# A change to a kernel

A Trainium2 kernel in raw Bass. Each change is traced through the code before it is run; then its result is given, and at the end why.

## The inputs

From the reference program:

~~~python
D_MODEL = 2048
BATCH = 1
SEQ = 512
DEPTH = 1
D_PLE = 256
RMS_EPS = 1e-6
POOL_WINDOWS = (2, 4, 8, 16)
N_POOL_GROUPS = 4
POOL_GROUP_DIM = 128
D_POOL = N_POOL_GROUPS * POOL_GROUP_DIM
N_HEADS = 12
QK_NOPE_DIM = 128
QK_ROPE_DIM = 64
QK_HEAD_DIM = QK_NOPE_DIM + QK_ROPE_DIM
V_HEAD_DIM = 128
Q_LORA_RANK = 512
KV_LORA_RANK = 512
D_ATTN = N_HEADS * V_HEAD_DIM
ROPE_THETA = 10000.0
Q_BLOCK = 128
D_MIX = D_POOL + D_ATTN
D_IN = D_POOL + Q_LORA_RANK + KV_LORA_RANK + QK_ROPE_DIM
PEER_HEADS = 8
PEER_N_KEYS = 128
PEER_N_EXPERTS = PEER_N_KEYS * PEER_N_KEYS
PEER_TOPK = 16
PEER_HALF_DIM = 128
PEER_QUERY_DIM = 2 * PEER_HALF_DIM
PEER_TOKEN_CHUNK = 128
PEER_V_SCALE = 0.5
kernel_name = "hymba_pool_mla_peer_block"
_drawn_inputs = setup_inputs
def setup_inputs(seed: int = 0) -> dict:
    key = jax.random.key(seed)
    ks = jax.random.split(key, 24)
    f32 = jnp.float32
    nrm = lambda k, shape, sc: jax.random.normal(k, shape, f32) * sc
    gain = lambda k, shape: 1.0 + 0.02 * jax.random.normal(k, shape, f32)
    L = DEPTH
    return {
        "x": jax.random.normal(ks[0], (BATCH, SEQ, D_MODEL), f32),
        "p": jax.random.normal(ks[1], (DEPTH, BATCH, SEQ, D_PLE), f32),
        "positions": jnp.broadcast_to(jnp.arange(SEQ, dtype=jnp.int32), (BATCH, SEQ)),
        "mix_norm_g": gain(ks[2], (L, D_MODEL)),
        "w_in": nrm(ks[3], (L, D_MODEL, D_IN), D_MODEL ** -0.5),
        "pool_w": nrm(ks[4], (L, N_POOL_GROUPS, POOL_GROUP_DIM, POOL_GROUP_DIM), POOL_GROUP_DIM ** -0.5),
        "pool_scale": gain(ks[5], (L, D_POOL)),
        "q_norm_g": gain(ks[6], (L, Q_LORA_RANK)),
        "w_uq": nrm(ks[7], (L, Q_LORA_RANK, N_HEADS * QK_HEAD_DIM), Q_LORA_RANK ** -0.5),
        "kv_norm_g": gain(ks[8], (L, KV_LORA_RANK)),
        "w_ukv": nrm(ks[9], (L, KV_LORA_RANK, N_HEADS * (QK_NOPE_DIM + V_HEAD_DIM)), KV_LORA_RANK ** -0.5),
        "w_o": nrm(ks[10], (L, D_MIX, D_MODEL), D_MIX ** -0.5),
        "ffn_norm_g": gain(ks[11], (L, D_MODEL)),
        "peer_wq": nrm(ks[12], (L, D_MODEL, PEER_HEADS * PEER_QUERY_DIM), D_MODEL ** -0.5),
        "peer_sub_keys": nrm(ks[13], (L, PEER_HEADS, 2, PEER_N_KEYS, PEER_HALF_DIM), PEER_HALF_DIM ** -0.5),
        "peer_u": nrm(ks[14], (L, PEER_N_EXPERTS, D_MODEL), D_MODEL ** -0.5),
        "peer_v": nrm(ks[15], (L, PEER_N_EXPERTS, D_MODEL), PEER_V_SCALE),
        "ple_norm_g": gain(ks[16], (L, D_MODEL)),
        "ple_w_gate": nrm(ks[17], (L, D_MODEL, D_MODEL), D_MODEL ** -0.5),
        "ple_w_proj": nrm(ks[18], (L, D_PLE, D_MODEL), D_PLE ** -0.5),
        "final_norm_g": gain(ks[19], (D_MODEL,)),
    }
def setup_inputs(seed=0):
    import zlib
    import numpy as np
    out = dict(_drawn_inputs(seed))
    spreads = {}
    factors = {'pool_scale': 18.488,
     'q_norm_g': 5.738,
     'kv_norm_g': 4.477,
     'ple_norm_g': 64.0,
     'final_norm_g': 8.472,
     'ffn_norm_g': 5.907}
    for name, (base, spread) in spreads.items():
        noise = np.random.default_rng([zlib.crc32(name.encode()), seed]).standard_normal(out[name].shape)
        drawn = base * np.exp(spread * noise) if base else spread * noise
        out[name] = __import__('jax').numpy.asarray(drawn.astype(out[name].dtype))
    for name, factor in factors.items():
        out[name] = (out[name] * factor).astype(out[name].dtype)
    return out
~~~

## The kernel

This version passes the check below. Parts that the changes do not touch are left out, as marked.

~~~python
from contextlib import ExitStack
import concourse.bass as bass
import numpy as np
from concourse import mybir
F32 = mybir.dt.float32
F32R = mybir.dt.float32r
BF16 = mybir.dt.bfloat16
U32 = mybir.dt.uint32
I32 = mybir.dt.int32
ALU = mybir.AluOpType
ACT = mybir.ActivationFunctionType
AX = mybir.AxisListType
P = 128
T = 512
D = 2048
DC = D // P
TC = T // P
EPS = 1e-6
HEADS = 12
LC = 512 // P
QK = 192
SCALE = QK ** -0.5
WINDOWS = (2, 4, 8, 16)
PH = 8
TOPK = 16
NK = 128
HK = PH * TOPK
D_PLE = 256
U_IN = 0
N_IN = 13
U_HEAD = U_IN + N_IN
U_WO = U_HEAD + HEADS
U_WQ = U_WO + DC
U_PEER = U_WQ + 2 * PH
GROUP = 4
N_GROUPS = NK // GROUP
N_PEER = 2 * NK
U_PROJ = U_PEER + N_PEER
U_GATE = U_PROJ + 2
N_UNITS = U_GATE + DC
C_IDENT, C_IOTA, C_MASK, C_DUP = 0, 128, 256, 384
C_GAIN = 512
G_MIX, G_FFN, G_PLE, G_FIN, G_Q, G_KV, G_POOL = (C_GAIN + o for o in (0, 16, 32, 48, 64, 68, 72))
N_GAIN = 76
TB = 32
N_TB = T // TB
OH = 8
def build_block(nc, x_t, p_t, positions, gains, consts, rope_cols, pool_inv, w_in, pool_w, w_head,
                w_o, w_q, keys, u_t, v, w_proj, w_gate, out_t):
    ctx = ExitStack()
    with ctx:
        base = (nc.sbuf_base + 63) // 64 * 64
        g_dram = nc.dram_tensor("gate_matrix", (N_TB, P, NK, TB), F32, kind="Internal").ap()
        def at(name, offset, shape, dtype=F32):
            return nc.alloc_sbuf_tensor_at(name, shape, dtype, offset=base + offset)
        K = 1024
# ... lines 57 to 59 left out
        h_at, one, two, rest = 40 * K, 72 * K, 136 * K, 200 * K
        h = at("h", h_at, [P, DC, T])
        x1_hi = at("x1_hi", one, [P, DC, T], F32R)
        x1_lo = at("x1_lo", one + 32 * K, [P, DC, T], F32R)
        x2_hi = at("x2_hi", two, [P, DC, T], F32R)
        x2_lo = at("x2_lo", two + 32 * K, [P, DC, T], F32R)
# ... lines 66 to 76 left out
        rinv = at("rinv", rest + 3 * K, [P, T])
# ... lines 78 to 120 left out
        hk_t = [at(f"hk_t{i}", one + 2 * K * i, [P, T]) for i in range(3)]
        one_i = [at(f"one_i{i}", one + (6 + 4 * i) * K, [P, OH, NK]) for i in range(2)]
        one_g = [at(f"one_g{i}", one + (14 + 4 * i) * K, [P, OH, NK]) for i in range(2)]
        one_j = [at(f"one_j{i}", one + (22 + 4 * i) * K, [P, OH, NK]) for i in range(2)]
        g_blk = [at(f"g_blk{i}", one + (30 + 16 * i) * K, [P, NK, TB]) for i in range(2)]
        a_hi = [at(f"a_hi{i}", one + 2 * K * i, [P, T], F32R) for i in range(5)]
        a_lo = [at(f"a_lo{i}", one + (10 + 2 * i) * K, [P, T], F32R) for i in range(5)]
        g_tile = [at(f"g_tile{i}", one + (20 + 8 * i) * K, [P, N_TB, GROUP, TB]) for i in range(2)]
        h_s = at("h_s", one + 36 * K, [P, T])
        h_g = at("h_g", one + 38 * K, [P, T])
        h_a = at("h_a", one + 40 * K, [P, T])
        pt = at("pt", one + 44 * K, [P, 2, T])
# ... lines 133 to 138 left out
        bank = [ctx.enter_context(nc.psum_tensor(f"bank{i}", [P, T], F32)) for i in range(8)]
        def sem(name):
            return ctx.enter_context(nc.semaphore(name))
# ... lines 142 to 144 left out
        weights_used = sem("weights_used")
# ... lines 146 to 150 left out
        x1_ready = sem("x1_ready")
# ... lines 152 to 194 left out
        picked_ready = sem("picked_ready")
        gate_in = sem("gate_in")
        gate_exp = sem("gate_exp")
        hk_turned = sem("hk_turned")
        hk_ready = sem("hk_ready")
        oh_i = sem("oh_i")
        oh_g = sem("oh_g")
        oh_j = sem("oh_j")
        g_done = sem("g_done")
        g_out = sem("g_out")
        g_stored = [sem(f"g_stored{i}") for i in range(2)]
        g_in = [sem(f"g_in{i}") for i in range(2)]
        e_scaled, e_gelu, e_gated, e_hi, e_ready = (
            sem(f"e_{n}") for n in ("scaled", "gelu", "gated", "hi", "ready"))
# ... lines 209 to 212 left out
        x3_hi_ready, x3_ready, h3_sq = (sem(f"x3_{n}") for n in ("hi", "ready", "sq"))
# ... lines 214 to 218 left out
        PER_TOPK = 20
        ROPE_STEPS = 11
        ACC = DC + 1
        def a_slot(m, par):
            return m if m or not par else GROUP
        def chunk(tensor, n):
            if isinstance(n, int):
                return tensor[:, n, :]
            return tensor[:, bass.ds(n, 1), :].rearrange("p a t -> p (a t)")
        def peer_unit(g, k):
            return U_PEER + 1 + 8 * g + k
        def peer_slot(k):
            return (U_PEER + 1 + k) % 2
        block = ctx.enter_context(nc.Block())
        @block.sync
        def _(sp):
            def load_unit(u, halves):
                for s in range(2):
                    if not isinstance(u, int) or u > 0:
                        sp.wait_ge(lo_ready, 2 * u - 1 + s)
                    dst, src = halves(s)
                    sp.dma_start(dst, src).then_inc(raw_loaded[s], 16)
            def packed(w, n):
                return lambda s: (raw[s][:, :, :], w[n, :, 8 * s:8 * s + 8, :])
            def v_part(g, quarter):
                vr = v.rearrange("(g m e) (q c) -> g q e m c", g=N_GROUPS, m=GROUP, q=4)
                return lambda s: (raw[s][:, :, :].rearrange("p (m c) e -> p m (c e)", m=2),
                                  vr[g, quarter, :, 2 * s:2 * s + 2, :])
# ... lines 247 to 269 left out
            load_unit(U_WQ, packed(w_q, 0))
            sp.wait_ge(weights_used, U_WQ)
            sp.dma_start(k_all[:, :, :], keys).then_inc(keys_in, 16)
            with sp.Fori(1, 2 * PH) as n:
                load_unit(n + U_WQ, packed(w_q, n))
            load_unit(U_PEER, packed(u_t, 0))
            load_unit(U_PEER + 1, packed(u_t, 1))
            with sp.Fori(0, N_TB // 2) as b2:
                for s in range(2):
                    sp.wait_ge(g_out, (TB // OH) * 2 * (2 * b2 + s + 1))
                    sp.dma_start(g_dram[2 * b2 + s], g_blk[s][:, :, :]).then_inc(g_stored[s], 16)
            for s in range(2):
                sp.wait_ge(g_stored[s], 16 * (N_TB // 2))
            def load_g(g, par):
                sp.dma_start(g_tile[par][:, :, :, :],
                             g_dram[:, :, bass.ds(g * GROUP, GROUP), :].rearrange("b j i t -> j b i t")
                             ).then_inc(g_in[par], 16)
            def peer_group(g, par, first=False, last=False):
                for m in range(1, GROUP):
                    if not (first and m == 1):
                        load_unit(peer_unit(g, m - 1), packed(u_t, g * GROUP + m))
                if not last:
                    if not first:
                        sp.wait_ge(e_gated, GROUP * g)
                    load_g(g + 1, 1 - par)
                    load_unit(peer_unit(g, 3), packed(u_t, (g + 1) * GROUP))
                for q in range(4):
                    load_unit(peer_unit(g, 4 + q - (1 if last else 0)), v_part(g, q))
            load_g(0, 0)
            sp.dma_start(pt[:, :, :], p_t).then_inc(p_in, 16)
            peer_group(0, 0, first=True)
# ... lines 301 to 315 left out
        def _(pe):
# ... lines 317 to 319 left out
                return pe.matmul(out, w_lo[slot][:, blk, :], m_hi, start=False, stop=last)
            def half_in(u, s):
                pe.wait_ge(lo_ready, 2 * u + 1 + s)
            def unit(u, slot, out, x_hi, x_lo):
                for b in range(16):
                    if b % 8 == 0:
                        half_in(u, b // 8)
                    mm = passes(out[:, :], b, slot, x_hi[:, b, :], x_lo[:, b, :], b == 0, b == 15)
                mm.then_inc(weights_used, 1)
            def in_unit(u, slot):
                if not isinstance(u, int) or u >= 2:
                    pe.wait_ge(in_out, u - 1)
                unit(u, slot, bank[slot], x1_hi, x1_lo)
            pe.wait_ge(x1_ready, DC)
            in_unit(0, 0)
            pe.wait_ge(pool_step, DC - 1)
            pe.matmul(bank[7][:, :], ones[:, :], x_acc[:, :], start=True, stop=True).then_inc(stat_sum, 1)
            with pe.Fori(0, 2) as i:
# ... lines 338 to 440 left out
            def key_scores(n, k):
                pe.wait_ge(q_ready, n + 1)
                for t in range(TC):
                    mm = pe.matmul(bank[2 + k][:, t * P:(t + 1) * P], q_f[k][:, t * P:(t + 1) * P],
                                   chunk(k_all, n), start=True, stop=True)
                mm.then_inc(s_done, 1)
# ... lines 447 to 450 left out
            unit(U_WQ + 1, (U_WQ + 1) % 2, bank[1], x2_hi, x2_lo)
            pe.wait_ge(keys_in, 16)
            key_scores(0, 0)
            def query_head(hd):
                for k in range(2):
                    n = 2 * hd + k
                    pe.wait_ge(q_ready, n - 1)
                    unit(n + U_WQ, (U_WQ + k) % 2, bank[k], x2_hi, x2_lo)
                    if not isinstance(n, int) or n > 2:
                        pe.wait_ge(s_ready, n - 2)
                    key_scores(n - 1, (k + 1) % 2)
            query_head(1)
            with pe.Fori(2, PH) as hd:
                query_head(hd)
            pe.wait_ge(s_ready, 2 * PH - 2)
            key_scores(2 * PH - 1, 1)
            pe.wait_ge(topk_step, PER_TOPK * PH)
            pe.wait_ge(s_ready, 2 * PH)
            for i in range(3):
                for t in range(TC):
                    mm = pe.transpose(bank[2 + i][:, t * P:(t + 1) * P],
                                      sel[i][:, t, :, :].rearrange("p h k -> p (h k)"), ident[:, :])
                mm.then_inc(hk_turned, 1)
            def g_group(q, s, first=False):
                pe.wait_ge(oh_g, q + 1)
                pe.wait_ge(oh_j, q + 1)
                for half in range(2):
                    out = bank[6 + half]
                    if not first:
                        pe.wait_ge(g_out, 2 * q - 1 + half)
                    for t in range(4):
                        o = 4 * half + t
                        mm = pe.matmul(out[:, t * P:(t + 1) * P], one_j[s][:, o, :], one_g[s][:, o, :],
                                       start=True, stop=True)
                    mm.then_inc(g_done, 1)
            g_group(0, 0, first=True)
            g_group(1, 1)
            with pe.Fori(1, T // OH // 2) as q2:
                for s in range(2):
                    g_group(2 * q2 + s, s)
            def first_product(j, u, slot, b, first=False):
                if not first:
                    pe.wait_ge(e_scaled, j - 1)
                unit(u, slot, bank[b], x2_hi, x2_lo)
            def second_product(g, par, q, u, slot, first=False):
                if q == 0:
                    pe.wait_ge(e_ready, GROUP * g + GROUP)
                half_in(u, 0)
                half_in(u, 1)
                for c in range(4):
                    if not (first and q == 0):
                        pe.wait_ge(v_added, 16 * g + 4 * q - 3 + c)
                    for m in range(GROUP):
                        a = a_slot(m, par)
                        mm = passes(bank[2 + c][:, :], 4 * m + c, slot, a_hi[a][:, :], a_lo[a][:, :],
                                    m == 0, m == GROUP - 1)
                    mm.then_inc(v_done if c < 3 else weights_used, 1)
            def peer_group(g, par, first=False, last=False):
                for m in range(1, GROUP):
                    first_product(g * GROUP + m, peer_unit(g, m - 1), peer_slot(m - 1), m % 2, first and m == 1)
                if not last:
                    first_product((g + 1) * GROUP, peer_unit(g, 3), peer_slot(3), 0)
                for q in range(4):
                    k = 4 + q - (1 if last else 0)
                    second_product(g, par, q, peer_unit(g, k), peer_slot(k), first)
            first_product(0, U_PEER, U_PEER % 2, 0, first=True)
            peer_group(0, 0, first=True)
            peer_group(1, 1)
            with pe.Fori(1, N_GROUPS // 2 - 1) as g2:
# ... lines 520 to 547 left out
        def _(act):
            def hi(u, slot, halves=(0, 1)):
                for s in halves:
                    act.wait_ge(raw_loaded[s], 16 * u + 16)
                    if s == 0 and not (isinstance(u, int) and u < 2):
                        act.wait_ge(weights_used, u - 1)
                    act.activation(w_hi[slot][:, 8 * s:8 * s + 8, :], raw[s][:, :, :], ACT.Copy)\
                       .then_inc(hi_ready, 1)
            def alone():
                act.wait_ge(small_in, 16)
# ... lines 558 to 651 left out
            def score_out(n, k):
                act.wait_ge(s_done, n + 1)
                act.activation(s_f[k][:, :, :].rearrange("p t n -> p (t n)"), bank[2 + k][:, :], ACT.Copy)\
                   .then_inc(s_ready, 1)
            def gates(hd):
                act.wait_ge(gate_in, hd + 1)
                act.activation(b_exp[:, :, :], b_exp[:, :, :], ACT.Exp).then_inc(gate_exp, 1)
            hi(U_WQ + 1, (U_WQ + 1) % 2)
            std(3, rinv)
            hi(U_WQ + 2, (U_WQ + 2) % 2)
            score_out(0, 0)
            with act.Fori(1, PH) as i:
                hi(2 * i + U_WQ + 1, (U_WQ + 1) % 2)
                score_out(2 * i - 1, 1)
                hi(2 * i + U_WQ + 2, (U_WQ + 2) % 2)
                gates(i - 1)
                score_out(2 * i, 0)
            score_out(2 * PH - 1, 1)
            gates(PH - 1)
            for i in range(3):
                act.wait_ge(hk_turned, i + 1)
                act.activation(hk_t[i][:, :], bank[2 + i][:, :], ACT.Copy).then_inc(hk_ready, 1)
            def g_evict(blk2, s, q):
                for half in range(2):
                    act.wait_ge(g_done, 2 * ((TB // OH) * (2 * blk2 + s) + q) + half + 1)
                    t0 = OH * q + 4 * half
                    act.activation(g_blk[s][:, :, t0:t0 + 4].rearrange("p i t -> p t i"),
                                   bank[6 + half][:, :].rearrange("p (t i) -> p t i", i=NK), ACT.Copy)\
                       .then_inc(g_out, 1)
            for s in range(2):
                for q in range(TB // OH):
                    g_evict(0, s, q)
            with act.Fori(1, N_TB // 2) as b2:
                for s in range(2):
                    act.wait_ge(g_stored[s], 16 * b2)
                    for q in range(TB // OH):
                        g_evict(b2, s, q)
            def activate(j, a):
                act.wait_ge(e_scaled, j + 1)
                act.activation(h_g[:, :], h_s[:, :], ACT.Gelu_apprx_tanh).then_inc(e_gelu, 1)
                act.wait_ge(e_gated, j + 1)
                act.activation(a_hi[a][:, :], h_a[:, :], ACT.Copy).then_inc(e_hi, 1)
# ... lines 694 to 698 left out
                    act.wait_ge(acc_step, ACC + c)
                act.activation(bank[6 + c % 2][:, :], h[:, c, :], ACT.Square).then_inc(h3_sq, 1)
            def peer_group(g, par, last=False):
                for m in range(1, GROUP):
                    hi(peer_unit(g, m), peer_slot(m))
                    activate(g * GROUP + m, a_slot(m, par))
                if not last:
                    hi(peer_unit(g, 4), peer_slot(4))
                    activate((g + 1) * GROUP, a_slot(0, 1 - par))
                for q in range(4):
                    k = 5 + q - (1 if last else 0)
                    hi(peer_unit(g, k), peer_slot(k))
                    if last:
                        for c in range(4 * q, 4 * q + 4):
                            third_hi(c)
            for s in range(2):
                act.wait_ge(g_stored[s], 16 * (N_TB // 2))
            act.wait_ge(p_in, 16)
            for c in range(2):
                act.activation(pt_hi[:, c, :], pt[:, c, :], ACT.Copy).then_inc(p_hi, 1)
            hi(U_PEER + 1, peer_slot(0))
            activate(0, a_slot(0, 0))
            with act.Fori(0, N_GROUPS // 2 - 1) as g2:
                peer_group(2 * g2, 0)
# ... lines 723 to 751 left out
        def _(dve):
            def lo(u, slot, halves=(0, 1)):
                for s in halves:
                    dve.wait_ge(hi_ready, 2 * u + s + 1)
                    dve.tensor_tensor(w_lo[slot][:, 8 * s:8 * s + 8, :], raw[s][:, :, :],
                                      w_hi[slot][:, 8 * s:8 * s + 8, :].bitcast(F32), ALU.subtract)\
                       .then_inc(lo_ready, 1)
# ... lines 759 to 902 left out
            def step_by_step(done):
                k = [0]
                def step(ins, max_next=False):
                    k[0] += 1
                    ins.then_inc(topk_step, 1)
                    if max_next:
                        before_max(topk_step, done + k[0])
                    else:
                        dve.wait_ge(topk_step, done + k[0])
                return step, k
            def query_out(n, k):
                dve.wait_ge(weights_used, n + U_WQ + 1)
                dve.tensor_tensor(q_f[k][:, :], bank[k][:, :], rinv[:, :], ALU.mult).then_inc(q_ready, 1)
            LOWEST = -3.0e38
            def top16(step, values, index, src, cut, n):
# ... lines 918 to 930 left out
            def half_topk(step, n, p):
                before_max(s_ready, n + 1)
                top16(step, t_v[p], t_i[p], s_f[p], s_cut, NK)
                step(dve.tensor_copy(t_if[p][:, :, :], t_i[p][:, :, :]))
            def pair_topk(step, hd):
                step(dve.tensor_tensor(cand[:, :, :, :],
                                       t_v[0][:, :, :].unsqueeze(3).to_broadcast([P, TC, TOPK, TOPK]),
                                       t_v[1][:, :, :].unsqueeze(2).to_broadcast([P, TC, TOPK, TOPK]), ALU.add),
                     max_next=True)
                top16(step, b_v, b_pos, cand[:, :, :, :].rearrange("p t a b -> p t (a b)"), cand_cut, TOPK * TOPK)
                dve.tensor_tensor(b_exp[:, :, :], b_v[:, :, :], b_v[:, :, 0:1].to_broadcast([P, TC, TOPK]),
                                  ALU.subtract).then_inc(gate_in, 1)
                flat = b_pos[:, :, :].rearrange("p t k -> p (t k)")
                dve.tensor_scalar(pos_hl[0][:, :], flat, 4, None, ALU.logical_shift_right)
# ... lines 945 to 960 left out
                    ins = dve.tensor_reduce(chosen(p), picked[p][:, :, :].rearrange("p (t k) m -> p t k m", t=TC),
                                            AX.X, ALU.add)
                step(ins)
            def topk_head(hd, between=None):
                step, k = step_by_step(PER_TOPK * hd)
                half_topk(step, 2 * hd, 0)
                if between:
                    between()
                half_topk(step, 2 * hd + 1, 1)
                pair_topk(step, hd)
                assert k[0] == PER_TOPK
            lo(U_WQ + 1, (U_WQ + 1) % 2)
            inverse(3, rinv, D)
            query_out(0, 0)
            lo(U_WQ + 2, (U_WQ + 2) % 2)
            query_out(1, 1)
            with dve.Fori(1, PH) as i:
                lo(2 * i + U_WQ + 1, (U_WQ + 1) % 2)
                def next_query():
                    query_out(2 * i, 0)
                    lo(2 * i + U_WQ + 2, (U_WQ + 2) % 2)
                topk_head(i - 1, next_query)
                query_out(2 * i + 1, 1)
            topk_head(PH - 1)
            def one_hots(q, s, first=False):
                o = [P, OH, NK]
                if not first:
                    dve.wait_ge(oh_g, q - 1)
                dve.tensor_tensor(one_i[s][:, :, :], iota[:, None, :].to_broadcast(o),
                                  hk_t[0][:, bass.ds(OH * q, OH)].unsqueeze(2).to_broadcast(o), ALU.is_equal)\
                   .then_inc(oh_i, 1)
                if not first:
                    dve.wait_ge(g_done, 2 * q - 2)
                dve.tensor_tensor(one_j[s][:, :, :], iota[:, None, :].to_broadcast(o),
                                  hk_t[1][:, bass.ds(OH * q, OH)].unsqueeze(2).to_broadcast(o), ALU.is_equal)\
                   .then_inc(oh_j, 1)
            dve.wait_ge(hk_ready, 3)
            one_hots(0, 0, first=True)
            one_hots(1, 1, first=True)
            with dve.Fori(1, T // OH // 2) as q2:
                for s in range(2):
                    one_hots(2 * q2 + s, s)
            def activated(j, m, n_tile, b, a):
                par, n = n_tile
                dve.wait_ge(weights_used, n_unit[0] + 1)
                dve.tensor_tensor(h_s[:, :], bank[b][:, :], rinv[:, :], ALU.mult).then_inc(e_scaled, 1)
                dve.wait_ge(e_gelu, j + 1)
                dve.wait_ge(g_in[par], 16 * n + 16)
                dve.tensor_tensor(h_a[:, :].rearrange("p (b t) -> p b t", t=TB),
                                  h_g[:, :].rearrange("p (b t) -> p b t", t=TB), g_tile[par][:, :, m, :], ALU.mult)\
                   .then_inc(e_gated, 1)
                dve.wait_ge(e_hi, j + 1)
                dve.tensor_tensor(a_lo[a][:, :], h_a[:, :], a_hi[a][:, :].bitcast(F32), ALU.subtract)\
                   .then_inc(e_ready, 1)
            n_unit = [0]
            def peer_group(g, g2, par, last=False):
                for m in range(1, GROUP):
                    lo(peer_unit(g, m), peer_slot(m))
                    n_unit[0] = peer_unit(g, m - 1)
                    activated(g * GROUP + m, m, (par, g2), m % 2, a_slot(m, par))
                if not last:
                    lo(peer_unit(g, 4), peer_slot(4))
                    n_unit[0] = peer_unit(g, 3)
                    activated((g + 1) * GROUP, 0, (1 - par, g2 + par), 0, a_slot(0, 1 - par))
                for q in range(4):
                    k = 4 + q - (1 if last else 0)
                    lo(peer_unit(g, k + 1), peer_slot(k + 1), halves=(0,))
                    for c in range(4):
                        if c < 3:
                            dve.wait_ge(v_done, 12 * g + 3 * q + c + 1)
                        else:
                            dve.wait_ge(weights_used, peer_unit(g, k) + 1)
                        hc = h[:, 4 * q + c, :]
                        dve.tensor_tensor(hc, bank[2 + c][:, :], hc, ALU.add).then_inc(v_added, 1)
                        if c == 0:
                            lo(peer_unit(g, k + 1), peer_slot(k + 1), halves=(1,))
                    if last:
                        for c in range(4 * q, 4 * q + 4):
                            third_lo(c)
# ... lines 1040 to 1049 left out
                dve.tensor_tensor(pt_lo[:, c, :], pt[:, c, :], pt_hi[:, c, :].bitcast(F32), ALU.subtract)\
                   .then_inc(p_ready, 1)
            acc_clear(1)
            lo(U_PEER + 1, peer_slot(0))
            n_unit[0] = U_PEER
            activated(0, 0, (0, 0), 0, a_slot(0, 0))
            with dve.Fori(0, N_GROUPS // 2 - 1) as g2:
                peer_group(2 * g2, g2, 0)
                peer_group(2 * g2 + 1, g2, 1)
# ... lines 1059 to 1150 left out
def _rope_columns():
    freq = np.float32(10000.0) ** (-np.arange(0, 64, 2, dtype=np.float32) / np.float32(64))
    phase = np.repeat(np.array([np.pi / 2, np.pi / 2, np.pi, 0.0]), 32)
    return np.stack([np.tile(freq, 4), phase], 1).astype(np.float32)
# ... lines 1155 to 1157 left out
def kernel(x, p, positions, mix_norm_g, w_in, pool_w, pool_scale, q_norm_g, w_uq, kv_norm_g, w_ukv, w_o,
# ... lines 1159 to 1190 left out
    aps = {n: nc.dram_tensor(f"in_{n}", v.shape, mybir.dt.from_np(v.dtype), kind="ExternalInput").ap()
           for n, v in arrays.items()}
    out = nc.dram_tensor("out_t", (P, DC, T), F32, kind="ExternalOutput").ap()
# ... lines 1194 to 1197 left out
~~~

## The check

Each version is built for the chip and then run in the instruction-level simulator with its race detector on. The run must end, and the outputs must be finite and agree with the reference within bounds. A version can fail by a data race, a semaphore race, a deadlock, NaN or inf, wrong values, a read of memory that it has not written, or a refusal by the build. The simulator fills memory that was never written with NaN and refuses most reads of bytes that still belong to an earlier tile. The race detector takes semaphore waits and drains, with what follows from them, as order. Queue order serves between TensorE's matmuls and transposes, except in the row-tile case below; on another engine it does not order a compute instruction's write after an earlier compute instruction's read, whatever the distance. It also counts as data races, when nothing orders them, two engines on one PSUM bank and 32-partition quadrant, reads included; two matmuls from different row tiles of one tiling mode into one bank and quadrant; and two Pool instructions in which different Q7 cores both read or both write the same 16 partitions, the cores being counted from each operand's start partition. A wait on an engine's compute instruction covers its earlier compute instructions. Most reads of SBUF or PSUM bytes last written under another tensor's name are refused, padding included.

## Change 1, to the kernel above

~~~diff
--- before.py
+++ after.py
@@ -31,10 +31,14 @@
 U_HEAD = U_IN + N_IN
 U_WO = U_HEAD + HEADS
 U_WQ = U_WO + DC
-U_PEER = U_WQ + 2 * PH
 GROUP = 4
 N_GROUPS = NK // GROUP
-N_PEER = 2 * NK
+U_ALONE = U_WQ + 2 * PH + 2 * (PH - 1)
+ALONE = 3
+U_BLOCK = U_ALONE + ALONE
+U_PEER = U_WQ + 2 * PH + N_GROUPS
+PER_GROUP = 7
+N_PEER = PER_GROUP * N_GROUPS
 U_PROJ = U_PEER + N_PEER
 U_GATE = U_PROJ + 2
 N_UNITS = U_GATE + DC
@@ -50,6 +54,7 @@
     ctx = ExitStack()
     with ctx:
         base = (nc.sbuf_base + 63) // 64 * 64
+        h_dram = nc.dram_tensor("spilled_scores", (N_GROUPS, P, T), F32, kind="Internal").ap()
         g_dram = nc.dram_tensor("gate_matrix", (N_TB, P, NK, TB), F32, kind="Internal").ap()
         def at(name, offset, shape, dtype=F32):
             return nc.alloc_sbuf_tensor_at(name, shape, dtype, offset=base + offset)
@@ -123,9 +128,11 @@
         one_g = [at(f"one_g{i}", one + (14 + 4 * i) * K, [P, OH, NK]) for i in range(2)]
         one_j = [at(f"one_j{i}", one + (22 + 4 * i) * K, [P, OH, NK]) for i in range(2)]
         g_blk = [at(f"g_blk{i}", one + (30 + 16 * i) * K, [P, NK, TB]) for i in range(2)]
+        h_out = at("h_out", one + 62 * K, [P, T])
         a_hi = [at(f"a_hi{i}", one + 2 * K * i, [P, T], F32R) for i in range(5)]
         a_lo = [at(f"a_lo{i}", one + (10 + 2 * i) * K, [P, T], F32R) for i in range(5)]
         g_tile = [at(f"g_tile{i}", one + (20 + 8 * i) * K, [P, N_TB, GROUP, TB]) for i in range(2)]
+        h_pre = [at(f"h_pre{i}", one + (56 + 2 * i) * K, [P, T]) for i in range(2)]
         h_s = at("h_s", one + 36 * K, [P, T])
         h_g = at("h_g", one + 38 * K, [P, T])
         h_a = at("h_a", one + 40 * K, [P, T])
@@ -195,6 +202,9 @@
         picked_ready = sem("picked_ready")
         gate_in = sem("gate_in")
         gate_exp = sem("gate_exp")
+        spill_out = sem("spill_out")
+        spill_stored = sem("spill_stored")
+        h_in = [sem(f"h_in{i}") for i in range(2)]
         hk_turned = sem("hk_turned")
         hk_ready = sem("hk_ready")
         oh_i = sem("oh_i")
@@ -226,9 +236,11 @@
                 return tensor[:, n, :]
             return tensor[:, bass.ds(n, 1), :].rearrange("p a t -> p (a t)")
         def peer_unit(g, k):
-            return U_PEER + 1 + 8 * g + k
-        def peer_slot(k):
-            return (U_PEER + 1 + k) % 2
+            return g * PER_GROUP + U_PEER + 1 + k
+        def peer_slot(k, par):
+            return (U_PEER + 1 + k + par) % 2
+        def spilled(n):
+            return n * GROUP + GROUP - 1
         block = ctx.enter_context(nc.Block())
         @block.sync
         def _(sp):
@@ -270,31 +282,44 @@
             load_unit(U_WQ, packed(w_q, 0))
             sp.wait_ge(weights_used, U_WQ)
             sp.dma_start(k_all[:, :, :], keys).then_inc(keys_in, 16)
-            with sp.Fori(1, 2 * PH) as n:
-                load_unit(n + U_WQ, packed(w_q, n))
-            load_unit(U_PEER, packed(u_t, 0))
-            load_unit(U_PEER + 1, packed(u_t, 1))
-            with sp.Fori(0, N_TB // 2) as b2:
+            load_unit(U_WQ + 1, packed(w_q, 1))
+            with sp.Fori(1, PH) as i:
+                for k in range(2):
+                    load_unit(4 * i + U_WQ - 2 + 2 * k, packed(w_q, 2 * i + k))
+                    load_unit(4 * i + U_WQ - 1 + 2 * k, packed(u_t, spilled(2 * i - 2 + k)))
+            for n in range(ALONE + 2):
+                load_unit(U_ALONE + n, packed(u_t, spilled(2 * (PH - 1) + n)))
+            def store_block(b, s):
+                sp.wait_ge(g_out, (TB // OH) * 2 * (b + 1))
+                sp.dma_start(g_dram[b], g_blk[s][:, :, :]).then_inc(g_stored[s], 16)
+            with sp.Fori(0, N_TB // 2 - 2) as b2:
                 for s in range(2):
-                    sp.wait_ge(g_out, (TB // OH) * 2 * (2 * b2 + s + 1))
-                    sp.dma_start(g_dram[2 * b2 + s], g_blk[s][:, :, :]).then_inc(g_stored[s], 16)
+                    load_unit(2 * b2 + s + U_BLOCK + 2, packed(u_t, spilled(2 * b2 + s + 2 * PH + 3)))
+                    store_block(2 * b2 + s, s)
+            load_unit(U_PEER - 1, packed(u_t, spilled(N_GROUPS - 1)))
+            store_block(N_TB - 4, 0)
+            for n in range(3):
+                load_unit(U_PEER + n, packed(u_t, n))
+                store_block(N_TB - 3 + n, (n + 1) % 2)
             for s in range(2):
                 sp.wait_ge(g_stored[s], 16 * (N_TB // 2))
+            sp.wait_ge(spill_stored, 16 * N_GROUPS)
             def load_g(g, par):
                 sp.dma_start(g_tile[par][:, :, :, :],
                              g_dram[:, :, bass.ds(g * GROUP, GROUP), :].rearrange("b j i t -> j b i t")
                              ).then_inc(g_in[par], 16)
+                sp.dma_start(h_pre[par][:, :], h_dram[g]).then_inc(h_in[par], 16)
             def peer_group(g, par, first=False, last=False):
-                for m in range(1, GROUP):
-                    if not (first and m == 1):
+                if not first:
+                    for m in range(1, GROUP - 1):
                         load_unit(peer_unit(g, m - 1), packed(u_t, g * GROUP + m))
                 if not last:
                     if not first:
                         sp.wait_ge(e_gated, GROUP * g)
                     load_g(g + 1, 1 - par)
-                    load_unit(peer_unit(g, 3), packed(u_t, (g + 1) * GROUP))
+                    load_unit(peer_unit(g, 2), packed(u_t, (g + 1) * GROUP))
                 for q in range(4):
-                    load_unit(peer_unit(g, 4 + q - (1 if last else 0)), v_part(g, q))
+                    load_unit(peer_unit(g, 3 + q - (1 if last else 0)), v_part(g, q))
             load_g(0, 0)
             sp.dma_start(pt[:, :, :], p_t).then_inc(p_in, 16)
             peer_group(0, 0, first=True)
@@ -320,18 +345,22 @@
                 return pe.matmul(out, w_lo[slot][:, blk, :], m_hi, start=False, stop=last)
             def half_in(u, s):
                 pe.wait_ge(lo_ready, 2 * u + 1 + s)
-            def unit(u, slot, out, x_hi, x_lo):
+            def unit(u, slot, out, x_hi, x_lo, before=None, quarter_done=None):
                 for b in range(16):
                     if b % 8 == 0:
                         half_in(u, b // 8)
+                    if before:
+                        before(b)
                     mm = passes(out[:, :], b, slot, x_hi[:, b, :], x_lo[:, b, :], b == 0, b == 15)
-                mm.then_inc(weights_used, 1)
+                    if b == 15:
+                        mm.then_inc(weights_used, 1)
+                    if quarter_done and b % 4 == 3:
+                        quarter_done(b // 4)
             def in_unit(u, slot):
                 if not isinstance(u, int) or u >= 2:
                     pe.wait_ge(in_out, u - 1)
                 unit(u, slot, bank[slot], x1_hi, x1_lo)
-            pe.wait_ge(x1_ready, DC)
-            in_unit(0, 0)
+            unit(0, 0, bank[0], x1_hi, x1_lo, before=lambda b: pe.wait_ge(x1_ready, b + 1))
             pe.wait_ge(pool_step, DC - 1)
             pe.matmul(bank[7][:, :], ones[:, :], x_acc[:, :], start=True, stop=True).then_inc(stat_sum, 1)
             with pe.Fori(0, 2) as i:
@@ -451,24 +480,31 @@
             unit(U_WQ + 1, (U_WQ + 1) % 2, bank[1], x2_hi, x2_lo)
             pe.wait_ge(keys_in, 16)
             key_scores(0, 0)
+            def spill(n, k, u, slot, quarter_done=None):
+                if not isinstance(n, int) or n >= 2:
+                    pe.wait_ge(spill_out, n - 1)
+                unit(u, slot, bank[4 + k], x2_hi, x2_lo, quarter_done=quarter_done)
             def query_head(hd):
                 for k in range(2):
                     n = 2 * hd + k
                     pe.wait_ge(q_ready, n - 1)
-                    unit(n + U_WQ, (U_WQ + k) % 2, bank[k], x2_hi, x2_lo)
+                    unit(4 * hd + U_WQ - 2 + 2 * k, U_WQ % 2, bank[k], x2_hi, x2_lo)
                     if not isinstance(n, int) or n > 2:
                         pe.wait_ge(s_ready, n - 2)
                     key_scores(n - 1, (k + 1) % 2)
+                    spill(n - 2, k, 4 * hd + U_WQ - 1 + 2 * k, (U_WQ + 1) % 2)
             query_head(1)
             with pe.Fori(2, PH) as hd:
                 query_head(hd)
             pe.wait_ge(s_ready, 2 * PH - 2)
             key_scores(2 * PH - 1, 1)
+            for e in range(ALONE):
+                spill(2 * (PH - 1) + e, e % 2, U_ALONE + e, (U_ALONE + e) % 2)
             pe.wait_ge(topk_step, PER_TOPK * PH)
             pe.wait_ge(s_ready, 2 * PH)
             for i in range(3):
                 for t in range(TC):
-                    mm = pe.transpose(bank[2 + i][:, t * P:(t + 1) * P],
+                    mm = pe.transpose(bank[i][:, t * P:(t + 1) * P],
                                       sel[i][:, t, :, :].rearrange("p h k -> p (h k)"), ident[:, :])
                 mm.then_inc(hk_turned, 1)
             def g_group(q, s, first=False):
@@ -483,14 +519,21 @@
                         mm = pe.matmul(out[:, t * P:(t + 1) * P], one_j[s][:, o, :], one_g[s][:, o, :],
                                        start=True, stop=True)
                     mm.then_inc(g_done, 1)
-            g_group(0, 0, first=True)
-            g_group(1, 1)
-            with pe.Fori(1, T // OH // 2) as q2:
-                for s in range(2):
-                    g_group(2 * q2 + s, s)
-            def first_product(j, u, slot, b, first=False):
-                if not first:
-                    pe.wait_ge(e_scaled, j - 1)
+            def g_block(b, k):
+                n = b + 2 * (PH - 1) + ALONE
+                spill(n, (ALONE + k) % 2, b + U_BLOCK, (U_BLOCK + k) % 2, quarter_done=groups(b))
+            def groups(b):
+                return lambda e: g_group(b * (TB // OH) + e, e % 2, first=isinstance(b, int) and b == 0 and e == 0)
+            g_block(0, 0)
+            g_block(1, 1)
+            with pe.Fori(1, N_TB // 2 - 1) as b2:
+                for k in range(2):
+                    g_block(2 * b2 + k, k)
+            g_block(N_TB - 2, 0)
+            unit(U_PEER, U_PEER % 2, bank[0], x2_hi, x2_lo, quarter_done=groups(N_TB - 1))
+            def first_product(u, slot, b, scaled):
+                if scaled is not None:
+                    pe.wait_ge(e_scaled, scaled)
                 unit(u, slot, bank[b], x2_hi, x2_lo)
             def second_product(g, par, q, u, slot, first=False):
                 if q == 0:
@@ -506,14 +549,12 @@
                                     m == 0, m == GROUP - 1)
                     mm.then_inc(v_done if c < 3 else weights_used, 1)
             def peer_group(g, par, first=False, last=False):
-                for m in range(1, GROUP):
-                    first_product(g * GROUP + m, peer_unit(g, m - 1), peer_slot(m - 1), m % 2, first and m == 1)
-                if not last:
-                    first_product((g + 1) * GROUP, peer_unit(g, 3), peer_slot(3), 0)
+                for k, scaled in enumerate((g * GROUP - 1, g * GROUP + 1, g * GROUP + 2)[:2 if last else 3]):
+                    first_product(peer_unit(g, k), peer_slot(k, par), (1 + k + par) % 2,
+                                  None if first and k == 0 else scaled)
                 for q in range(4):
-                    k = 4 + q - (1 if last else 0)
-                    second_product(g, par, q, peer_unit(g, k), peer_slot(k), first)
-            first_product(0, U_PEER, U_PEER % 2, 0, first=True)
+                    k = 3 + q - (1 if last else 0)
+                    second_product(g, par, q, peer_unit(g, k), peer_slot(k, par), first)
             peer_group(0, 0, first=True)
             peer_group(1, 1)
             with pe.Fori(1, N_GROUPS // 2 - 1) as g2:
@@ -656,36 +697,66 @@
             def gates(hd):
                 act.wait_ge(gate_in, hd + 1)
                 act.activation(b_exp[:, :, :], b_exp[:, :, :], ACT.Exp).then_inc(gate_exp, 1)
+            def spill(n, k, u):
+                if not isinstance(n, int) or n >= 1:
+                    alone()
+                    act.wait_ge(spill_stored, 16 * n)
+                act.wait_ge(weights_used, u + 1)
+                act.activation(h_out[:, :], bank[4 + k][:, :], ACT.Copy).then_inc(spill_out, 1)
+                act.wait_ge(spill_out, n + 1)
+                act.dma_start(h_dram[n], h_out[:, :]).then_inc(spill_stored, 16)
             hi(U_WQ + 1, (U_WQ + 1) % 2)
             std(3, rinv)
-            hi(U_WQ + 2, (U_WQ + 2) % 2)
+            hi(U_WQ + 2, U_WQ % 2)
             score_out(0, 0)
-            with act.Fori(1, PH) as i:
-                hi(2 * i + U_WQ + 1, (U_WQ + 1) % 2)
+            def choice(i):
+                u = 4 * i + U_WQ - 2
+                hi(u + 1, (U_WQ + 1) % 2)
                 score_out(2 * i - 1, 1)
-                hi(2 * i + U_WQ + 2, (U_WQ + 2) % 2)
+                hi(u + 2, U_WQ % 2)
+                spill(2 * i - 2, 0, u + 1)
+                hi(u + 3, (U_WQ + 1) % 2)
+                score_out(2 * i, 0)
+                hi(u + 4, U_WQ % 2)
                 gates(i - 1)
-                score_out(2 * i, 0)
+                spill(2 * i - 1, 1, u + 3)
+            choice(1)
+            with act.Fori(2, PH) as i:
+                choice(i)
             score_out(2 * PH - 1, 1)
-            gates(PH - 1)
+            for e in range(ALONE):
+                hi(U_ALONE + e + 1, (U_ALONE + e + 1) % 2)
+                if e == ALONE - 1:
+                    gates(PH - 1)
+                spill(2 * (PH - 1) + e, e % 2, U_ALONE + e)
             for i in range(3):
                 act.wait_ge(hk_turned, i + 1)
-                act.activation(hk_t[i][:, :], bank[2 + i][:, :], ACT.Copy).then_inc(hk_ready, 1)
-            def g_evict(blk2, s, q):
+                act.activation(hk_t[i][:, :], bank[i][:, :], ACT.Copy).then_inc(hk_ready, 1)
+            def g_evict(b, s, q):
                 for half in range(2):
-                    act.wait_ge(g_done, 2 * ((TB // OH) * (2 * blk2 + s) + q) + half + 1)
+                    act.wait_ge(g_done, 2 * ((TB // OH) * b + q) + half + 1)
                     t0 = OH * q + 4 * half
                     act.activation(g_blk[s][:, :, t0:t0 + 4].rearrange("p i t -> p t i"),
                                    bank[6 + half][:, :].rearrange("p (t i) -> p t i", i=NK), ACT.Copy)\
                        .then_inc(g_out, 1)
+            def g_block(b, s, last=False):
+                g_evict(b, s, 0)
+                hi(b + U_BLOCK + 1, (U_BLOCK + 1 + s) % 2, halves=(0,))
+                g_evict(b, s, 1)
+                hi(b + U_BLOCK + 1, (U_BLOCK + 1 + s) % 2, halves=(1,))
+                g_evict(b, s, 2)
+                if not last:
+                    spill(b + 2 * (PH - 1) + ALONE, (ALONE + s) % 2, b + U_BLOCK)
+                g_evict(b, s, 3)
             for s in range(2):
-                for q in range(TB // OH):
-                    g_evict(0, s, q)
-            with act.Fori(1, N_TB // 2) as b2:
+                g_block(s, s)
+            with act.Fori(1, N_TB // 2 - 1) as b2:
                 for s in range(2):
                     act.wait_ge(g_stored[s], 16 * b2)
-                    for q in range(TB // OH):
-                        g_evict(b2, s, q)
+                    g_block(2 * b2 + s, s)
+            for s in range(2):
+                act.wait_ge(g_stored[s], 16 * (N_TB // 2 - 1))
+                g_block(N_TB - 2 + s, s, last=s == 1)
             def activate(j, a):
                 act.wait_ge(e_scaled, j + 1)
                 act.activation(h_g[:, :], h_s[:, :], ACT.Gelu_apprx_tanh).then_inc(e_gelu, 1)
@@ -699,15 +770,17 @@
                     act.wait_ge(acc_step, ACC + c)
                 act.activation(bank[6 + c % 2][:, :], h[:, c, :], ACT.Square).then_inc(h3_sq, 1)
             def peer_group(g, par, last=False):
-                for m in range(1, GROUP):
-                    hi(peer_unit(g, m), peer_slot(m))
-                    activate(g * GROUP + m, a_slot(m, par))
+                for k in range(2):
+                    hi(peer_unit(g, k + 1), peer_slot(k + 1, par))
+                    activate(g * GROUP + k + 1, a_slot(k + 1, par))
                 if not last:
-                    hi(peer_unit(g, 4), peer_slot(4))
+                    hi(peer_unit(g, 3), peer_slot(3, par))
+                activate(g * GROUP + 3, a_slot(3, par))
+                if not last:
                     activate((g + 1) * GROUP, a_slot(0, 1 - par))
                 for q in range(4):
-                    k = 5 + q - (1 if last else 0)
-                    hi(peer_unit(g, k), peer_slot(k))
+                    k = 4 + q - (1 if last else 0)
+                    hi(peer_unit(g, k), peer_slot(k, par))
                     if last:
                         for c in range(4 * q, 4 * q + 4):
                             third_hi(c)
@@ -716,7 +789,6 @@
             act.wait_ge(p_in, 16)
             for c in range(2):
                 act.activation(pt_hi[:, c, :], pt[:, c, :], ACT.Copy).then_inc(p_hi, 1)
-            hi(U_PEER + 1, peer_slot(0))
             activate(0, a_slot(0, 0))
             with act.Fori(0, N_GROUPS // 2 - 1) as g2:
                 peer_group(2 * g2, 0)
@@ -910,8 +982,8 @@
                     else:
                         dve.wait_ge(topk_step, done + k[0])
                 return step, k
-            def query_out(n, k):
-                dve.wait_ge(weights_used, n + U_WQ + 1)
+            def query_out(n, k, u):
+                dve.wait_ge(weights_used, u + 1)
                 dve.tensor_tensor(q_f[k][:, :], bank[k][:, :], rinv[:, :], ALU.mult).then_inc(q_ready, 1)
             LOWEST = -3.0e38
             def top16(step, values, index, src, cut, n):
@@ -932,12 +1004,13 @@
                 before_max(s_ready, n + 1)
                 top16(step, t_v[p], t_i[p], s_f[p], s_cut, NK)
                 step(dve.tensor_copy(t_if[p][:, :, :], t_i[p][:, :, :]))
-            def pair_topk(step, hd):
+            def best_pairs(step):
                 step(dve.tensor_tensor(cand[:, :, :, :],
                                        t_v[0][:, :, :].unsqueeze(3).to_broadcast([P, TC, TOPK, TOPK]),
                                        t_v[1][:, :, :].unsqueeze(2).to_broadcast([P, TC, TOPK, TOPK]), ALU.add),
                      max_next=True)
                 top16(step, b_v, b_pos, cand[:, :, :, :].rearrange("p t a b -> p t (a b)"), cand_cut, TOPK * TOPK)
+            def keys_and_gates(step, hd):
                 dve.tensor_tensor(b_exp[:, :, :], b_v[:, :, :], b_v[:, :, 0:1].to_broadcast([P, TC, TOPK]),
                                   ALU.subtract).then_inc(gate_in, 1)
                 flat = b_pos[:, :, :].rearrange("p t k -> p (t k)")
@@ -961,27 +1034,33 @@
                     ins = dve.tensor_reduce(chosen(p), picked[p][:, :, :].rearrange("p (t k) m -> p t k m", t=TC),
                                             AX.X, ALU.add)
                 step(ins)
-            def topk_head(hd, between=None):
-                step, k = step_by_step(PER_TOPK * hd)
-                half_topk(step, 2 * hd, 0)
-                if between:
-                    between()
-                half_topk(step, 2 * hd + 1, 1)
-                pair_topk(step, hd)
-                assert k[0] == PER_TOPK
             lo(U_WQ + 1, (U_WQ + 1) % 2)
             inverse(3, rinv, D)
-            query_out(0, 0)
-            lo(U_WQ + 2, (U_WQ + 2) % 2)
-            query_out(1, 1)
+            query_out(0, 0, U_WQ)
+            lo(U_WQ + 2, U_WQ % 2)
+            query_out(1, 1, U_WQ + 1)
             with dve.Fori(1, PH) as i:
-                lo(2 * i + U_WQ + 1, (U_WQ + 1) % 2)
-                def next_query():
-                    query_out(2 * i, 0)
-                    lo(2 * i + U_WQ + 2, (U_WQ + 2) % 2)
-                topk_head(i - 1, next_query)
-                query_out(2 * i + 1, 1)
-            topk_head(PH - 1)
+                u = 4 * i + U_WQ - 2
+                step, k = step_by_step(PER_TOPK * (i - 1))
+                lo(u + 1, (U_WQ + 1) % 2)
+                half_topk(step, 2 * i - 2, 0)
+                query_out(2 * i, 0, u)
+                lo(u + 2, U_WQ % 2)
+                half_topk(step, 2 * i - 1, 1)
+                lo(u + 3, (U_WQ + 1) % 2)
+                best_pairs(step)
+                query_out(2 * i + 1, 1, u + 2)
+                lo(u + 4, U_WQ % 2)
+                keys_and_gates(step, i - 1)
+                assert k[0] == PER_TOPK
+            step, k = step_by_step(PER_TOPK * (PH - 1))
+            lo(U_ALONE + 1, (U_ALONE + 1) % 2)
+            half_topk(step, 2 * PH - 2, 0)
+            half_topk(step, 2 * PH - 1, 1)
+            lo(U_ALONE + 2, U_ALONE % 2)
+            best_pairs(step)
+            lo(U_ALONE + 3, (U_ALONE + 1) % 2)
+            keys_and_gates(step, PH - 1)
             def one_hots(q, s, first=False):
                 o = [P, OH, NK]
                 if not first:
@@ -995,15 +1074,25 @@
                                   hk_t[1][:, bass.ds(OH * q, OH)].unsqueeze(2).to_broadcast(o), ALU.is_equal)\
                    .then_inc(oh_j, 1)
             dve.wait_ge(hk_ready, 3)
-            one_hots(0, 0, first=True)
-            one_hots(1, 1, first=True)
-            with dve.Fori(1, T // OH // 2) as q2:
+            def g_block(b, s, first=False):
+                for e in range(TB // OH):
+                    one_hots((TB // OH) * b + e, e % 2, first=first and e < 2)
+                    if e in (1, 2):
+                        lo(b + U_BLOCK + 1, (U_BLOCK + 1 + s) % 2, halves=(e - 1,))
+            g_block(0, 0, first=True)
+            g_block(1, 1)
+            with dve.Fori(1, N_TB // 2) as b2:
                 for s in range(2):
-                    one_hots(2 * q2 + s, s)
-            def activated(j, m, n_tile, b, a):
-                par, n = n_tile
-                dve.wait_ge(weights_used, n_unit[0] + 1)
-                dve.tensor_tensor(h_s[:, :], bank[b][:, :], rinv[:, :], ALU.mult).then_inc(e_scaled, 1)
+                    g_block(2 * b2 + s, s)
+            def activated(j, m, par, n, u, b):
+                a = a_slot(m, par)
+                if m == GROUP - 1:
+                    dve.wait_ge(h_in[par], 16 * n + 16)
+                    scores = h_pre[par]
+                else:
+                    dve.wait_ge(weights_used, u + 1)
+                    scores = bank[b]
+                dve.tensor_tensor(h_s[:, :], scores[:, :], rinv[:, :], ALU.mult).then_inc(e_scaled, 1)
                 dve.wait_ge(e_gelu, j + 1)
                 dve.wait_ge(g_in[par], 16 * n + 16)
                 dve.tensor_tensor(h_a[:, :].rearrange("p (b t) -> p b t", t=TB),
@@ -1012,19 +1101,18 @@
                 dve.wait_ge(e_hi, j + 1)
                 dve.tensor_tensor(a_lo[a][:, :], h_a[:, :], a_hi[a][:, :].bitcast(F32), ALU.subtract)\
                    .then_inc(e_ready, 1)
-            n_unit = [0]
             def peer_group(g, g2, par, last=False):
-                for m in range(1, GROUP):
-                    lo(peer_unit(g, m), peer_slot(m))
-                    n_unit[0] = peer_unit(g, m - 1)
-                    activated(g * GROUP + m, m, (par, g2), m % 2, a_slot(m, par))
+                for k in range(2):
+                    lo(peer_unit(g, k + 1), peer_slot(k + 1, par))
+                    activated(g * GROUP + k + 1, k + 1, par, g2, peer_unit(g, k), (1 + k + par) % 2)
                 if not last:
-                    lo(peer_unit(g, 4), peer_slot(4))
-                    n_unit[0] = peer_unit(g, 3)
-                    activated((g + 1) * GROUP, 0, (1 - par, g2 + par), 0, a_slot(0, 1 - par))
+                    lo(peer_unit(g, 3), peer_slot(3, par))
+                activated(g * GROUP + 3, 3, par, g2, None, None)
+                if not last:
+                    activated((g + 1) * GROUP, 0, 1 - par, g2 + par, peer_unit(g, 2), (3 + par) % 2)
                 for q in range(4):
-                    k = 4 + q - (1 if last else 0)
-                    lo(peer_unit(g, k + 1), peer_slot(k + 1), halves=(0,))
+                    k = 3 + q - (1 if last else 0)
+                    lo(peer_unit(g, k + 1), peer_slot(k + 1, par), halves=(0,))
                     for c in range(4):
                         if c < 3:
                             dve.wait_ge(v_done, 12 * g + 3 * q + c + 1)
@@ -1033,7 +1121,7 @@
                         hc = h[:, 4 * q + c, :]
                         dve.tensor_tensor(hc, bank[2 + c][:, :], hc, ALU.add).then_inc(v_added, 1)
                         if c == 0:
-                            lo(peer_unit(g, k + 1), peer_slot(k + 1), halves=(1,))
+                            lo(peer_unit(g, k + 1), peer_slot(k + 1, par), halves=(1,))
                     if last:
                         for c in range(4 * q, 4 * q + 4):
                             third_lo(c)
@@ -1050,9 +1138,7 @@
                 dve.tensor_tensor(pt_lo[:, c, :], pt[:, c, :], pt_hi[:, c, :].bitcast(F32), ALU.subtract)\
                    .then_inc(p_ready, 1)
             acc_clear(1)
-            lo(U_PEER + 1, peer_slot(0))
-            n_unit[0] = U_PEER
-            activated(0, 0, (0, 0), 0, a_slot(0, 0))
+            activated(0, 0, 0, 0, U_PEER, 0)
             with dve.Fori(0, N_GROUPS // 2 - 1) as g2:
                 peer_group(2 * g2, g2, 0)
                 peer_group(2 * g2 + 1, g2, 1)
~~~

### Trace

1. The hunks, in order.
- Constants: U_WQ = 41, U_ALONE = 71, U_BLOCK = 74, U_PEER = 89, PER_GROUP = 7, N_PEER = 224.
- `h_dram` (32, P, T) is added.
- `h_out` is added at one+62K, and `h_pre` at one+56K and one+58K.
- Semaphores `spill_out`, `spill_stored` and `h_in[2]` are added.
- `peer_unit` and `peer_slot` are rewritten, and `spilled` is added.
- SP: new load order, interleaved block stores, and `h_pre` loads.
- PE: hooks in `unit`; unit 0 waits `x1_ready` per chunk; spill units go to banks 4/5; transposes go to banks 0..2; g groups run inside units; three first products per group.
- ACT: `spill`, `choice`, `g_block`, new peer order.
- DVE: top-k is split up, `lo` is interleaved with one-hots, and m=3 reads `h_pre`.

2. Do the unit numbers agree? Choice iterations i=1..7 load 43..70 (i=1: w_q 2 at 43, spilled 0 at 44, w_q 3 at 45, spilled 1 at 46). Then 71..75 take spilled 14..18, the loop takes 76..87 with 19..30, 88 takes 31, and 89, 90, 91 take experts 0, 1, 2. Spills number 14 + 3 + 15 = 32. Peer units are 1 + 31·7 + 6 = 224, so U_PROJ = 313, the old 57 + 256. The tail keeps its numbers and parities.

3. Do slots follow parity? `peer_slot(k, par)` is (90+k+par)%2 and `peer_unit` is 90+7g+k, of parity g+k. In the query loop 43 and 45 use slot 1, while 44 and 46 use slot 0. In blocks, `hi(b + U_BLOCK + 1, (U_BLOCK + 1 + s) % 2)` gives 75 slot 1 and 90 slot 0. All agree.

4. Can the query phase deadlock? PE runs 43, scores 1, 44, 45, scores 2, 46, 47. ACT runs hi 44, score 1, hi 45, spill 0, hi 46, score 2, hi 47, gates 0, spill 1. DVE runs lo 44, half 0, query 2, lo 45, half 1, lo 46, pairs, query 3, lo 47, gates input. Score 2 needs unit 45 and query 2, both without gates 0. Gates 0 needs lo 47, whose hi precedes it. Spill 1 needs unit 46, whose lo precedes. A middle trip, i=4, repeats this at 55..59. At the end lo 71 is done in i=7; hi 72, spill 14, hi 73, spill 15, hi 74, gates 7, spill 16 meet lo 72, both halves, lo 73, pairs, lo 74 with no cycle.

5. `score_out(2 * i, 0)` now precedes `gates(i - 1)`. Can it overwrite `s_f[0]` while `half_topk` reads it? It waits `s_done`, from `key_scores(2i)`, which waits `pe.wait_ge(q_ready, n + 1)`. `query_out(2 * i, 0, u)` stands after `half_topk(step, 2 * i - 2, 0)` on DVE, and a wait on it covers the earlier reads. For `s_f[1]`, `query_out(2i+1)` of the previous trip stands after that trip's second half. Both are ordered.

6. `q_f[0]` is rewritten by query 2i after that unit's `weights_used`. Scores 2i-2 are issued before that unit on PE, whose matmuls complete in program order by the Trainium skill's TensorE page. Bank k is reused only after `q_ready >= n-1`. No hazard.

7. Spill banks: n uses 4 + n%2 (n=16 bank 4; n=17, block 0, `(ALONE + k) % 2` = 1, bank 5). `pe.wait_ge(spill_out, n - 1)` means n-2 was read out. ACT waits `weights_used u+1` before reading and `spill_stored 16*n` before rewriting `h_out`. `spill_out n+1` precedes the DMA. One DMA is in flight at a time, so no partial sum of 16 can mislead a wait. ACT may issue DMAs, and ACT may read PSUM fp32.

8. Transposes now use banks 0, 1, 2. Banks 0 and 1 were last read by query 14 and 15, before `topk_step` 160; bank 2 is covered by `s_ready` 16. Bank 4, dropped from this use, carries spill 16. This frees the PE from a wait rather than adding one.

9. Block phase, b=0: PE runs quarter 0 of unit 74, then group 0. ACT evicts 0, hi 75 half 0, evicts 1, half 1, evicts 2, spill 17, evicts 3. `weights_used` 75 comes at b==15, before group 3, and of the evictions group 3 needs only eviction 2, already issued ahead of the spill. DVE's lo half 0 follows one-hot 1, and half 1 follows one-hot 2, which needs group 0; ACT's hi needs groups 0 and 1. No cycle.
Middle, b=6: ACT waits store 4; SP issued load 80 before it, and load 81, needed by hi 81, follows store 5's needs only. End, b=15: hi 90 needs load 90, placed before store 14, and unit 88 done. Load 91 then needs lo 90, done in block 15, and store 15 follows.

10. Memory overlays: `g_blk[1]` is one+46K..62K, so `h_out` abuts it. `h_pre` lies inside `g_blk[1]`; SP loads it only after both `g_stored` reach 128, and after `sp.wait_ge(spill_stored, 16 * N_GROUPS)`, so every h_dram row is landed. Users of one+62K during top-k and of one+56K in lines 133 to 138 are not printed, so nothing is claimed of them.

11. Refill of `h_pre[1-par]` waits `e_gated >= 4g`, so j=4g-1, the last reader, is finished; its scaling read precedes its gating. `h_in` is per slot, and the next DMA on a slot is issued only after the earlier count was waited for. Group 2, slot 0: load after e_gated 4, n=1, threshold 32. Correct.

12. Peer banks: j=0 bank 0; group 0 k=0 bank 1, k=1 bank 0 after `e_scaled` 1, k=2 bank 1 after 2. Group 1: k=0 bank 0 after 3 (j=2), k=1 bank 1 after 5 (j=4), k=2 bank 0 after 6 (j=5). Group 2 k=0 bank 1 after 7 (j=6). DVE's `(1 + k + par) % 2` and `(3 + par) % 2` read these. In group 31, k=0,1 are products and k=2..5 are v parts; the last hi/lo is 313.

13. Does m=3, no longer tied to a PE unit, overwrite `a_hi[3]` early? DVE reaches it only after j=4g+2, which waits for unit k=1 of group g, behind all second products of group g-1. ACT's a_hi waits `e_gated`. Ordered. Second products' first use of banks 4/5 waits `e_ready` 4, behind ACT's e_hi, hence after spill 31.

14. Removed prelude lo/hi of U_PEER+1 is supplied by block 15. The `h_s` write over `g_blk[0]` still follows the `pt_lo` work, fed by ACT after `g_stored`; its wait line is left out.

15. Unit 0 with `x1_ready, b + 1`: the increments are left out; nothing printed shows another order than per chunk.

16. No fault was found. The riskiest access is `score_out(2i, 0)` moved ahead of the gates, closed by `q_ready` behind `half_topk`; next is `h_pre`, closed by `e_gated` and `spill_stored`. The forecast is a pass, with the unprinted overlays as the remaining risk.

Verdict before the run: it passes the check (chance of passing: 80 in 100).

### Result

The version passed the check.

## Why change 1 passed

A near version deadlocked:

~~~text
DeadlockException: Deadlock detected!
simulate(): machine quiescent with 17 timeline(s) still parked — deadlock:
  core 0 I-3108: parked on SemWait { wait: SyncWait { sync_type: semaphore, id: 161, ant_name: Some("topk_step"), wait_mode: sem_ge_imm, wait_value: Some(160), wait_reg: None }, receive_overhead_ns: 12 }
  core 0 I-392: parked on SemWait { wait: SyncWait { sync_type: semaphore, id: 103, ant_name: Some("lo_ready"), wait_mode: sem_ge_imm, wait_value: Some(149), wait_reg: None }, receive_overhead_ns: 0 }
[cut]
~~~

From that version to this one:

~~~diff
--- before.py
+++ after.py
@@ -726,7 +726,7 @@
             score_out(2 * PH - 1, 1)
             for e in range(ALONE):
+                hi(U_ALONE + e + 1, (U_ALONE + e + 1) % 2)
                 if e == ALONE - 1:
                     gates(PH - 1)
-                hi(U_ALONE + e + 1, (U_ALONE + e + 1) % 2)
                 spill(2 * (PH - 1) + e, e % 2, U_ALONE + e)
             for i in range(3):
~~~

The easiest place to break is the end of the query phase, where ACT and DVE each run a fixed order over three units.

For `e == ALONE - 1`, `hi(U_ALONE + e + 1, ...)` is `hi` of unit 74, and it stands before `gates(PH - 1)`. `gates` waits `gate_in` 8. DVE supplies that in `keys_and_gates(step, PH - 1)`, which comes after `lo(U_ALONE + 3, ...)`, the `lo` of unit 74, and that waits `hi_ready` from 149 on. With `hi` first, DVE gets its count and the gates follow.

The near version put `gates` first. ACT then waits for a `gate_in` that DVE cannot give before `hi` of unit 74, and that `hi` stands behind ACT's wait. The rule comes from the code: no wait in an engine's stream may depend on work issued later in that same stream.

The message fits. I-3108 is likely PE at `pe.wait_ge(topk_step, PER_TOPK * PH)`, 20 × 8 = 160, whose last step comes after the stuck `lo`. I-392 is likely SP loading unit 75, which waits `lo_ready` 2 × 75 − 1 = 149. The printed part does not show the ACT and DVE waits.

`choice` keeps the same order: `hi(u + 4, U_WQ % 2)` stands before `gates(i - 1)`.

The trace in hindsight. The forecast was right. Step 4 decided it: its order "hi 74, gates 7, spill 16" against "lo 74" before the gates' input is what the near version broke, though step 16 ranked `score_out` as the riskiest place.

Step 9 is false in "load 81, needed by hi 81, follows store 5's needs only". SP issues load 81 before `store_block(5, 1)`. It comes after store 4, whose wait is `g_out` 40, and its own waits are `lo_ready` 161 and 162. The conclusion there stands.

Steps 10, 14 and 15 left open the overlays at one+56K and one+62K, the wait before `pt_lo`, and the order of the `x1_ready` increments. The pass settles these for the simulator only; the chip was not run.

To carry over. When a change interleaves weight splitting with other work on two engines, write out both orders at the phase's end, and check that no wait on one engine stands ahead of the instruction that the other engine needs before it can give that count.
